# A change to a kernel

A Trainium2 kernel in raw Bass. Each change is traced through the code before it is run; then its result is given, and at the end why.

## The inputs

From the reference program:

~~~python
D_MODEL = 1024
BATCH = 1
SEQ = 256
DEPTH = 2
HEAD_DIM = 64
N_MIXERS = 2
DSW_GROUPS = ((128, 1), (512, 4), (2048, 16))
DSW_N_GROUPS = len(DSW_GROUPS)
DSW_HEADS_PER_GROUP = D_MODEL // (2 * HEAD_DIM)
DSW_HEADS = DSW_N_GROUPS * DSW_HEADS_PER_GROUP
DSW_OUT_WIDTH = DSW_HEADS_PER_GROUP * HEAD_DIM
MOBA_HEADS = D_MODEL // HEAD_DIM
MOBA_BLOCK = 256
MOBA_TOPK = 3
MOBA_Q_CHUNK = 32
D_FF = 4 * D_MODEL
REL_BUCKETS = 32
REL_MAX_DISTANCE = 2048
BIAS_HEADS = max(DSW_HEADS, MOBA_HEADS)
N_A_LAYERS = (DEPTH + 1) // 2
N_B_LAYERS = DEPTH // 2
EPS = 1e-6
NEG = -1e30
SCALE = HEAD_DIM ** -0.5
N_META = 16
N_Q_HEADS = 8
N_KV_HEADS = 2
GROUP = N_Q_HEADS // N_KV_HEADS
ATTN_WIDTH = N_Q_HEADS * HEAD_DIM
KV_WIDTH = N_KV_HEADS * HEAD_DIM
WINDOW = 128
BLOCK = 128
CONV_CH = D_MODEL // 2
CONV_WIDTH = 31
N_BUCKETS = 32
MAX_DISTANCE = 128
D_FF_2 = 2816
N_EXPERTS = 8
TOP_K = 2
D_EXPERT = 1408
N_DENSE = (DEPTH + 1) // 2
N_MOE = DEPTH // 2
ALPHA = (2 * DEPTH) ** 0.25
def setup_inputs(seed=0):
    out = dict(first_inputs(seed))
    for name, value in second_inputs(seed + 1).items():
        if name != "x":
            out[name + "_2"] = value
    return out
def setup_inputs(seed=0):
    import zlib
    import numpy as np
    out = dict(_drawn_inputs(seed))
    spreads = {}
    factors = {'norm_mix': 3.956,
     'a_q_gain': 8.0,
     'a_k_gain': 8.0,
     'b_q_gain': 8.0,
     'b_k_gain': 8.0,
     'conv_b_2': 4.421,
     'conv_ln_g_2': 6.049,
     'conv_ln_b_2': 8.0,
     'sinks_2': 8.0,
     'rel_bias_2': 2.677}
    for name, (base, spread) in spreads.items():
        noise = np.random.default_rng([zlib.crc32(name.encode()), seed]).standard_normal(out[name].shape)
        drawn = base * np.exp(spread * noise) if base else spread * noise
        out[name] = __import__('jax').numpy.asarray(drawn.astype(out[name].dtype))
    for name, factor in factors.items():
        out[name] = (out[name] * factor).astype(out[name].dtype)
    return out
~~~

## The kernel

This version passes the check below. Parts that the changes do not touch are left out, as marked.

~~~python
import math
from contextlib import ExitStack
import numpy as np
import concourse.bass as bass
from concourse import mybir
F32 = mybir.dt.float32
F32R = mybir.dt.float32r
I32 = mybir.dt.int32
ALU = mybir.AluOpType
ACT = mybir.ActivationFunctionType
AX = mybir.AxisListType.X
P = 128
D = 1024
KD = D // P
S = 256
# ... lines 16 to 78 left out
    def of(self, sem, key=0):
        return self.handle(sem), self.value.get((sem, key), 0) if self.dry else self.value[sem, key]
# ... lines 81 to 98 left out
class Wait:
    def __init__(self, eng):
        self.eng, self.seen = eng, {}
    def wait_ge(self, sem, value):
        if value > self.seen.get(sem.name, 0):
            self.eng.wait_ge(sem, value)
            self.seen[sem.name] = value
# ... lines 106 to 137 left out
def model_kernel(nc, w_d, x_d, meta_d, small_d, const_d, look_d, tab1_d, tab2_d, out_d):
    bias_d = nc.dram_tensor("bias_scratch", (56, JB), F32, kind="Internal").ap()
    ctx = ExitStack()
    with ctx:
# ... lines 142 to 152 left out
        RES = sb("res", [P, KD, T])
# ... lines 154 to 325 left out
        def tensor_program(w, pe):
# ... lines 327 to 888 left out
                    for tt in range(2):
                        pe.transpose(PS[b][:, tt * P:(tt + 1) * P], mine[:, tt, :].bitcast(F32), ident)
                    for tt in range(2):
                        ins = pe.matmul(PS[b][:, 256:257], mine[:, tt, :].bitcast(F32), cm[:, tt, x:x + 1], start=tt == 0, stop=tt == 1)
                    ins.then_inc(*m.inc("group_sp", ("select", x)))
                def scatter(x, js):
                    k = x % 2
                    for j in js:
                        b, old = bank(("scatter", x, j), ("added", (x, j)))
                        vacant(old)
                        w.wait_ge(*m.of("expert_low", (x, j // 2)))
                        for i in range(2):
                            o = k * 1024 + (2 * j + i) * P
                            pe.matmul(PS[b][:, i * S:(i + 1) * S], OH[:, o:o + P], SX[k][:, :], start=True, stop=False)
                            ins = pe.matmul(PS[b][:, i * S:(i + 1) * S], OL[:, o:o + P], SX[k][:, :], start=False, stop=True)
                        ins.then_inc(*m.inc("group_sp", ("scatter", x, j)))
                for x in range(8):
                    k, j = x % 2, x // 2
                    mine = slice(k * P, (k + 1) * P)
                    def between(gi, late):
                        if x == 0 and (gi, late) == (0, 0):
                            select(0)
                        if x > 0 and gi == 0:
                            scatter(x - 1, (2, 3) if late else (0, 1))
                        if x < 7 and (gi, late) == (1, 0):
                            select(x + 1)
                        if x < 6 and (gi, late) in ((1, 1), (2, 0)):
                            gather(j + 1, k * 2 + gi - 1, "group_sp")
                    def operand(kt):
                        w.wait_ge(*m.of("gathered_high", (j, kt)))
                        w.wait_ge(*m.of("gathered_low", (j, kt)))
                    turn = gate_up("sp", x, 1, lambda kt, i: GH[j % 2][:, kt, mine], lambda kt, i: GL[j % 2][:, kt, mine], operand, None,
                                   between)
                    down("sp", x, 1, lambda kt, i: SHH[k][:, kt, :], lambda kt, i: SHL[k][:, kt, :],
                         lambda g, kt: turn() if (g, kt) == (1, 0) else None, lambda g, i: [("expert_out", (x, g))])
                scatter(7, range(4))
            def every_token():
                def operand(kt):
                    w.wait_ge(*m.of("again_high", kt))
                    w.wait_ge(*m.of("again_low", kt))
                for x in range(8):
                    k = x % 2
                    turn = gate_up("et", x, 2, xh_t, xl_t, operand, None, lambda gi, late: None)
                    turn()
                    down("et", x, 2, lambda kt, i: EHH[k][:, kt, i * P:(i + 1) * P], lambda kt, i: EHL[k][:, kt, i * P:(i + 1) * P],
                         lambda g, kt: None, lambda g, i: [("summed", (x, g, i))])
                for tt in range(2):
                    for g in range(2):
                        b, old = bank(("back", tt, g), ("back_added", (tt, g)))
                        vacant(old)
                        w.wait_ge(*m.of("summed", (7, g, tt)))
                        for c in range(4):
                            ins = pe.transpose(PS[b][:, c * P:(c + 1) * P], ACC[:, tt, (g * 4 + c) * P:(g * 4 + c + 1) * P], ident)
                        ins.then_inc(*m.inc("group_et", ("back", tt, g)))
            def last_norm(tag, sem, keys):
                b, old = bank((tag, "last_mean"))
                vacant(old)
                for kt in range(KD):
                    w.wait_ge(*m.of(sem, keys[kt // 2]))
                    ins = pe.matmul(PS[b][:, 0:S], ones, RES[:, kt, M:T], start=kt == 0, stop=kt == KD - 1)
                ins.then_inc(*m.inc("last_sum", "mean"))
                b, old = bank((tag, "last_var"))
                vacant(old)
                for kt in range(KD):
                    w.wait_ge(*m.of("last_sq", kt // 2))
                    ins = pe.matmul(PS[b][:, 0:S], ones, SQ[:, kt, M:T], start=kt == 0, stop=kt == KD - 1)
                ins.then_inc(*m.inc("last_sum", "var"))
            warm_up(5)
            mixer(0)
            ffn_block(0)
            mixer(1)
            ffn_block(1)
            last_sums("f1", "mean_e")
            mix_layer(0, "mean_e")
            dense()
            mix_layer(1, "n2")
            route()
# ... lines 966 to 972 stand in the diff
            with w.eng.Else():
                every_token()
                m.other_arm("last_sum")
                last_norm("et", "back_added", [(1, 1)] * 4)
        class Splits:
            def __init__(self, split):
                self.at, self.made, self.split, self.held = 0, 0, split, False
            def enter(self, u):
                while self.made < min(u + NW, N_UNITS) and not self.held:
                    self.split(self.made)
                    self.made += 1
            def hold(self):
                self.held = True
            def go_on(self):
                self.held = False
                self.enter((self.at - 1) // UT)
            def one_ahead(self):
                self.split(self.made)
                self.made += 1
            def take(self, n):
                if self.at % UT == 0:
                    self.enter(self.at // UT)
                self.at += n
            def run(self, n):
                self.take(n)
                if self.at // UT > (self.at - n) // UT and self.at < N_UNITS * UT:
                    self.enter(self.at // UT)
        def unit_event(u):
            return "group", ("unit", u)
        def scalar_program(w, act):
            arm = ["group"]
            def first_half():
                w.wait_ge(*m.of("first_in"))
                act.activation(WH[0][:, 0:HALF], stg[0][:, 0:HALF], ACT.Copy).then_inc(*m.inc("first_high", 0))
            def second_half():
                w.wait_ge(*m.of("w_in0", 0))
                act.activation(WH[0][:, HALF:], stg[0][:, HALF:], ACT.Copy).then_inc(*m.inc("w_high", 0))
                sp.made = 1
            def split(u):
                w.wait_ge(*m.of(f"w_in{u % NS}", u))
                if u >= NW:
                    w.wait_ge(*m.of("group" if u - NW < MOE_UNIT else arm[0], ("unit", u - NW)))
                act.activation(WH[u % NW][:, :], stg[u % NS][:, :], ACT.Copy).then_inc(*m.inc("w_high", u))
            sp = Splits(split)
            def walk(NT, KT, evac=None):
                for nt in range(NT):
                    for kt in range(KT):
                        sp.take(1)
                    if evac is not None:
                        evac(nt)
            def walk_late(NT, KT, evac):
                for nt in range(NT):
                    sp.at += KT
                    evac(nt)
                    sp.enter((sp.at - 1) // UT)
            def bank(key):
                return PS[m.bank.get(key, 0)]
            def rms_high(gname, l, kt, st):
                high = XF[:, kt, 0, :] if gname == "nffn" else XH[:, kt, M:T]
                act.activation(high, RES[:, kt, M:T], ACT.Copy, scale=small(gname, l * 8 + kt)).then_inc(*m.inc("x_high", (st, kt)))
            def turn_pair(tag, a, i, j):
                n = len(j["chunks"])
                for g in range(0, n, 4):
                    nc = min(4, n - g)
                    w.wait_ge(*m.of("group", ("turn", tag, i, g)))
                    if i >= 3:
                        w.wait_ge(*m.of("group", ("pair", tag, (i - 3) // 2 * 2 + 1)))
                    act.activation(a["PT"][i % 3][:, g:g + nc, :].rearrange("p a b -> p (a b)"),
                                   bank(("turn", tag, i, g))[:, 0:nc * P], ACT.Copy).then_inc(*m.inc("turned_p", (tag, i, g)))
            def mixer(l):
                c, a, jobs = MIXER[l], mix1[l], JOBS1[l]
                plan, rest = PLAN1[l]
                D, st, n = c["deep"], f"m{l}", len(JOBS1[l])
                rst = st6[:, 1, 0:2]
                def step(i):
                    if D <= i < n + D:
                        turn_pair(st, a, i - D, jobs[i - D])
# ... lines 1050 to 1297 left out
            def residual(kts, scale, bias):
                for kt in kts:
                    w.wait_ge(*m.of("resid_y", kt))
                    act.activation(RES[:, kt, M:T], YT[kt % 4], ACT.Identity, bias=bias(kt), scale=scale).then_inc(*m.inc("resid", kt))
# ... lines 1302 to 1314 left out
                        act.activation(XTH[:, tt, sl], ZT[:, tt, sl], ACT.Copy).then_inc(*m.inc("xt_high", (tt, q)))
                    if q == 0:
                        w.wait_ge(*m.of("top_gap"))
                        act.activation(s1[:, :, 3:4], s1[:, :, 4:5], ACT.Exp).then_inc(*m.inc("top_exp", 0))
                for kt in range(0, KD, 2):
                    take_out(0, kt, "group")
                    gathered_high(0, kt)
                    gathered_high(0, kt + 1)
            def gate_up(tag, x, nT, HH, between, prev):
                pend = []
                def turn():
                    while pend:
                        gi, n0, nn, i = pend.pop(0)
                        w.wait_ge(*m.of(f"group_{tag}", ("ht", x, gi, i)))
                        if x >= 2:
                            w.wait_ge(*m.of(f"group_{tag}", ("down", x - 2, 1, nT - 1)))
                        act.activation(HH[:, n0:n0 + nn, i * P:(i + 1) * P],
                                       bank((tag, "ht", x, gi, i))[:, 0:nn * P].rearrange("p (a b) -> p a b", a=nn),
                                       ACT.Copy).then_inc(*m.inc(f"h_high_{tag}", (x, gi, i)))
                for gi, (n0, nn) in enumerate(GU):
                    for up in range(2):
                        for kt in range(KD):
                            sp.run(nn)
                        if up == 0:
                            turn()
                            between(gi, 0)
                    for i in range(nT):
                        j = i if nT == 2 else gi % 2
                        w.wait_ge(*m.of(f"group_{tag}", ("gu", x, gi, 0, i)))
                        if j in prev:
                            w.wait_ge(*m.of(f"hidden_{tag}", prev[j]))
                        act.activation(mtmp[j][:, 0:nn * P], bank((tag, "gu", x, gi, 0, i))[:, 0:nn * P],
                                       ACT.Silu).then_inc(*m.inc(f"gate_{tag}", (x, gi, i)))
                        prev[j] = (x, gi, i)
                        pend.append((gi, n0, nn, i))
                    between(gi, 1)
                return turn
            def sparse():
                prev = {}
                def select(x):
                    k, b = x % 2, bank(("select", x))
                    w.wait_ge(*m.of("group_sp", ("select", x)))
                    if x >= 2:
                        w.wait_ge(*m.of("group_sp", ("scatter", x - 2, 3)))
                    act.activation(SX[k][:, :], b[:, 0:256], ACT.Copy).then_inc(*m.inc("slots_copied", x))
                    act.activation(CO[:, k:k + 1], b[:, 256:257], ACT.Copy).then_inc(*m.inc("slots_out", x))
                for x in range(8):
                    k = x % 2
                    def between(gi, late):
                        if x == 0 and (gi, late) == (0, 0):
                            select(0)
                        if x == 0 and gi < 2:
                            residual(range(4 * gi + 2 * late, 4 * gi + 2 * late + 2), ALPHA, lambda kt: AB[:, kt:kt + 1])
                        if x < 7 and (gi, late) == (1, 0):
                            select(x + 1)
                        if x < 6 and (gi, late) in ((1, 1), (2, 0)):
                            gather(x // 2 + 1, k * 2 + gi - 1)
                    turn = gate_up("sp", x, 1, SHH[k], between, prev)
                    for g, kt in DOWN:
                        if (g, kt) == (1, 0):
                            turn()
                        sp.take(4)
                        if kt < 10:
                            continue
                        w.wait_ge(*m.of("group_sp", ("down", x, g, 0)))
                        w.wait_ge(*m.of("slots_out", x))
                        if x >= 1:
                            w.wait_ge(*m.of("expert_low", (x - 1, g)))
                        act.activation(OF[:, g * 512:(g + 1) * 512], bank(("sp", "down", x, g, 0))[:, :], ACT.Copy,
                                       scale=CO[:, k:k + 1]).then_inc(*m.inc("expert_out", (x, g)))
                        w.wait_ge(*m.last("expert_out"))
                        if x >= 2:
                            w.wait_ge(*m.of("group_sp", ("scatter", x - 2, 3)))
                        act.activation(OH[:, k * 1024 + g * 512:k * 1024 + (g + 1) * 512], OF[:, g * 512:(g + 1) * 512],
                                       ACT.Copy).then_inc(*m.inc("expert_high", (x, g)))
            def every_token():
                prev = {}
# ... lines 1392 to 1397 stand in the diff
                    turn()
                    for _ in DOWN:
                        sp.take(4)
            w.wait_ge(*m.of("seed"))
            act.activation(st6[:, 5, 62:63], st6[:, 5, 61:62], ACT.Copy).then_inc(*m.step("table"))
            w.wait_ge(*m.of("small_in"))
            mixer(0)
            ffn_block(0)
            mixer(1)
            ffn_block(1)
            split_norm("mean_e", "embb", 0)
            mix_layer(0)
            split_norm("n10", "ln1b", 0)
            dense()
            split_norm("n2", "ln2b", 0)
            mix_layer(1)
            route()
# ... lines 1415 to 1421 stand in the diff
            sp.at, sp.made, w.seen = state[0], state[1], dict(state[2])
            m.count["w_high"] = sp.made
            with w.eng.Else():
                arm[0] = "group_et"
                m.other_arm("resid")
                every_token()
                m.other_arm("last_sq", "last_guess", "last_out")
                last_norm()
        def vector_program(w, vec):
            def first_half():
                w.wait_ge(*m.of("first_high"))
                vec.tensor_tensor(WL[0][:, 0:HALF], stg[0][:, 0:HALF], WH[0][:, 0:HALF].bitcast(F32),
                                  ALU.subtract).then_inc(*m.inc("first_low", 0))
            def second_half():
                w.wait_ge(*m.of("w_high", 0))
                vec.tensor_tensor(WL[0][:, HALF:], stg[0][:, HALF:], WH[0][:, HALF:].bitcast(F32),
                                  ALU.subtract).then_inc(*m.inc("w_low_v", 0))
                sp.made = 1
            def split(u):
                w.wait_ge(*m.of("w_high", u))
                n = VW if u >= MOE_UNIT else UT * P
                vec.tensor_tensor(WL[u % NW][:, 0:n], stg[u % NS][:, 0:n], WH[u % NW][:, 0:n].bitcast(F32),
                                  ALU.subtract).then_inc(*m.inc("w_low_v", u))
            sp = Splits(split)
            def walk(NT, KT, evac=None):
                for nt in range(NT):
                    for kt in range(KT):
                        sp.take(1)
                    if evac is not None:
                        evac(nt)
            def walk_late(NT, KT, evac):
                for nt in range(NT):
                    sp.at += KT
                    evac(nt)
                    sp.enter((sp.at - 1) // UT)
            def bank(key):
                return PS[m.bank.get(key, 0)]
            def rsqrt(a, r, tmp, sem, key):
                vec.tensor_scalar(tmp.bitcast(I32), a.bitcast(I32), 1, None, ALU.logical_shift_right).then_inc(*m.step("v_step"))
                w.wait_ge(*m.last("v_step"))
                vec.tensor_scalar(r.bitcast(I32), tmp.bitcast(I32), -1.0, MAGIC, ALU.mult, ALU.add).then_inc(*m.step("v_step"))
                for n in range(3):
                    w.wait_ge(*m.last("v_step"))
                    vec.tensor_tensor(tmp, r, r, ALU.mult).then_inc(*m.step("v_step"))
                    w.wait_ge(*m.last("v_step"))
                    vec.scalar_tensor_tensor(tmp, tmp, -0.5, a, ALU.mult, ALU.mult).then_inc(*m.step("v_step"))
                    w.wait_ge(*m.last("v_step"))
                    ins = vec.scalar_tensor_tensor(r, tmp, 1.5, r, ALU.add, ALU.mult)
                    if n < 2:
                        ins.then_inc(*m.step("v_step"))
                ins.then_inc(*m.inc(sem, key))
            def token_stats(name, tiles, dst, scale, eps):
                for i, (c, n) in enumerate(tiles):
                    w.wait_ge(*m.of("group", (name, "sum", i)))
                    vec.tensor_scalar(dst[0:n, i:i + 1], bank((name, "sum", i))[0:n, 0:1], scale, eps, ALU.mult,
                                      ALU.add).then_inc(*m.inc("stat", (name, i)))
                w.wait_ge(*m.last("stat"))
            def rms_low(gname, l, kt, st):
                w.wait_ge(*m.of("x_high", (st, kt)))
                high, low = (XF[:, kt, 0, :], XF[:, kt, 1, :]) if gname == "nffn" else (XH[:, kt, M:T], XL[:, kt, M:T])
                vec.scalar_tensor_tensor(low, RES[:, kt, M:T], small(gname, l * 8 + kt), high.bitcast(F32), ALU.mult,
                                         ALU.subtract).then_inc(*m.inc("x_low", (st, kt)))
            def mixer(l):
                c, a, jobs = MIXER[l], mix1[l], JOBS1[l]
                plan, rest = PLAN1[l]
                D, st, n = c["deep"], f"m{l}", len(JOBS1[l])
                ssq, rr, rtmp = st6[:, 3, :], st6[:, 4, :], st6[:, 5, :]
                def step(i):
                    if i < n:
                        j = jobs[i]
                        nk, bias, L, z = j["nk"], j["add"], a["L"][i % D], a["z"][:, i % (D + 2), :]
                        nm = z[:, 0:1]
                        nb = bias.shape[1]
                        wd = nk // nb
                        w.wait_ge(*m.of(f"bias_in{l}", 2 if l == 0 else 0))
                        so_far = HUGE
                        for s0 in range(0, nb, 512 // wd):
                            s1 = min(nb, s0 + 512 // wd)
# ... lines 1500 to 1576 left out
                    vec.tensor_tensor(RES[:, nt, M:T], RES[:, nt, M:T], bank((f"wo{l}", nt))[:, 0:S], ALU.add).then_inc(*m.inc("res", (st, nt)))
# ... lines 1578 to 1615 left out
                    vec.tensor_tensor(RES[:, nt, M:T], RES[:, nt, M:T], XC[:, nt, M:T], ALU.add).then_inc(*m.inc("res", (st, nt)))
# ... lines 1617 to 1862 left out
            def take_out(j, kt, sem):
                q = kt // 4 * 2 + 1
                w.wait_ge(*m.of(sem, ("gather", j, q)))
                if j == 1:
                    w.wait_ge(*m.of("resid", KD - 1))
# ... lines 1868 to 1884 left out
            def residual(kts):
                for kt in kts:
                    y = YT[kt % 4]
                    if kt >= 4:
                        w.wait_ge(*m.of("resid", kt - 4))
# ... lines 1890 to 2013 left out
            def sparse():
                prev = {}
                def scatter(x, js):
                    for j in js:
# ... lines 2018 to 2021 left out
                        else:
                            w.wait_ge(*m.of("resid", 2 * j + 1))
                        vec.tensor_tensor(r, r, bank(("scatter", x, j))[:, :].rearrange("p (a b) -> p a b", a=2),
                                          ALU.add).then_inc(*m.inc("added", (x, j)))
                gates("sp")
                w.wait_ge(*m.of("mean", "n11"))
                for x in range(8):
                    k = x % 2
                    def between(gi, late):
                        if x == 0 and gi < 2:
                            residual(range(4 * gi + 2 * late, 4 * gi + 2 * late + 2))
                        if x > 0 and gi == 0:
                            scatter(x - 1, (2, 3) if late else (0, 1))
                        if x < 6 and k == 0 and gi == 0:
                            choose(x + 2 + late)
                        if x < 6 and (gi, late) in ((1, 1), (2, 0)):
                            gather(x // 2 + 1, k * 2 + gi - 1)
                    turn = gate_up("sp", x, 1, SHH[k], SHL[k], between, prev)
                    for g, kt in DOWN:
                        if (g, kt) == (1, 0):
                            turn()
                        sp.take(4)
                        if kt < 10:
                            continue
                        o = slice(k * 1024 + g * 512, k * 1024 + (g + 1) * 512)
                        w.wait_ge(*m.of("expert_high", (x, g)))
                        vec.tensor_tensor(OL[:, o], OF[:, g * 512:(g + 1) * 512], OH[:, o].bitcast(F32),
                                          ALU.subtract).then_inc(*m.inc("expert_low", (x, g)))
                scatter(7, range(4))
            def every_token():
                prev = {}
                gates("et")
                w.wait_ge(*m.of("mean", "n11"))
                residual(range(KD))
                for kt in range(KD):
                    w.wait_ge(*m.of("again_high", kt))
                    vec.tensor_tensor(XL[:, kt, :], RES[:, kt, :], XH[:, kt, :].bitcast(F32), ALU.subtract).then_inc(*m.inc("again_low", kt))
                    w.wait_ge(*m.of("again_low", kt))
                    w.wait_ge(*m.of("group", ("xt", 1, 1)))
                    vec.tensor_scalar(RES[:, kt, M:T], RES[:, kt, M:T], ALPHA, None, ALU.mult).then_inc(*m.inc("res_scaled", kt))
                for x in range(8):
                    turn = gate_up("et", x, 2, EHH[x % 2], EHL[x % 2], lambda gi, late: None, prev)
                    turn()
                    for g, kt in DOWN:
                        sp.take(4)
                        if kt < 10:
                            continue
                        for tt in range(2):
                            r, c = ACC[:, tt, g * 512:(g + 1) * 512], cm[:, tt, x:x + 1]
                            w.wait_ge(*m.of("group_et", ("down", x, g, tt)))
                            if x == 0:
                                w.wait_ge(*m.of("combine_et"))
                                vec.tensor_scalar(r, bank(("et", "down", x, g, tt))[:, :], c, None, ALU.mult).then_inc(*m.inc("summed", (x, g, tt)))
                            else:
                                w.wait_ge(*m.of("summed", (x - 1, g, tt)))
                                vec.scalar_tensor_tensor(r, bank(("et", "down", x, g, tt))[:, :], c, r, ALU.mult,
                                                         ALU.add).then_inc(*m.inc("summed", (x, g, tt)))
                w.wait_ge(*m.last("res_scaled"))
                for tt in range(2):
                    for g in range(2):
                        r = RES[:, g * 4:g * 4 + 4, M + tt * P:M + (tt + 1) * P]
                        w.wait_ge(*m.of("group_et", ("back", tt, g)))
                        vec.tensor_tensor(r, r, bank(("back", tt, g))[:, :].rearrange("p (a b) -> p a b", a=4),
                                          ALU.add).then_inc(*m.inc("back_added", (tt, g)))
            vec.memset(st6[:, 5, 61:62], 1.0).then_inc(*m.inc("seed", 0))
            w.wait_ge(*m.of("small_in"))
            w.wait_ge(*m.of("x_in"))
            mixer(0)
            ffn_block(0)
            mixer(1)
            ffn_block(1)
            split_norm("mean_e", "embg", "embb", 0)
            w.wait_ge(*m.of("taps_scaled"))
            mix_layer(0, "mean_e")
            split_norm("n10", "ln1g", "ln1b", 0)
            dense()
            split_norm("n2", "ln2g", "ln2b", 0)
            w.wait_ge(*m.of("group", "gains"))
            vec.tensor_copy(GB, bank("gains")[:, 0:17]).then_inc(*m.inc("gains_out", 0))
            mix_layer(1, "n2")
            route()
# ... lines 2103 to 2109 stand in the diff
            m.count["w_low_v"] = sp.made
            with w.eng.Else():
                m.other_arm("resid_y")
                every_token()
                m.other_arm("last_centred", "last_v", "last_step", "last_y")
                last_norm("et")
        def gpsimd_program(w, pool):
            def split(u):
                if u < MOE_UNIT:
                    return
                w.wait_ge(*m.of("w_high", u))
                pool.tensor_tensor(WL[u % NW][:, VW:], stg[u % NS][:, VW:], WH[u % NW][:, VW:].bitcast(F32),
                                   ALU.subtract).then_inc(*m.inc("w_low_g", u))
            sp = Splits(split)
            def walk(NT, KT, evac=None):
                for nt in range(NT):
                    for kt in range(KT):
                        sp.take(1)
                    if evac is not None:
                        evac(nt)
            def square(kt, st):
                pool.tensor_tensor(SQ[:, kt, M:T], RES[:, kt, M:T], RES[:, kt, M:T], ALU.mult).then_inc(*m.inc("x_sq", (st, kt)))
                if kt > 0:
                    w.wait_ge(*m.of("x_sq", (st, kt)))
                    if kt > 1:
                        w.wait_ge(*m.last("squares_added"))
                    pool.tensor_tensor(SQ[:, 0, M:T], SQ[:, 0, M:T], SQ[:, kt, M:T], ALU.add).then_inc(*m.inc("squares_added", (st, kt)))
                if kt == KD - 1:
                    m.also("squares_added", st)
            def toeplitz(dst, row, heads, at, n, rows, name, part):
                src = bass.AP(bias_d.tensor, row * JB + at - (rows - 1), [[1, rows], [JB, heads], [1, n]])
                pool.dma_start(dst, src).then_inc(*m.dma(name, part))
            def mixer(l):
                c, a, jobs = MIXER[l], mix1[l], JOBS1[l]
                plan, rest = PLAN1[l]
                D, st = c["deep"], f"m{l}"
                def step(i):
                    if 1 <= i <= len(jobs) - 2:
                        L = a["L"][(i - 1) % D][:, 0:jobs[i - 1]["nk"]]
                        w.wait_ge(*m.of("recip", (st, i - 1)))
                        pool.tensor_scalar(L, L, a["z"][:, (i - 1) % (D + 2), 4:5], None, ALU.mult).then_inc(*m.inc("shares", (st, i - 1)))
                if l == 0:
                    w.wait_ge(*m.of("w_low_v", 0))
                    pool.tensor_tensor(SQ[:, 0:4, M:T], RES[:, 0:4, M:T], RES[:, 0:4, M:T], ALU.mult).then_inc(*m.inc("x_sq", st))
                for bi, (gi, kind) in enumerate(c["order"]):
                    for kt in range(KD):
                        sp.take(2)
                        if (bi, kt) in plan:
                            step(plan[bi, kt])
                    if kind < 2:
                        for tt in range(2):
                            i = kind * 2 + tt
                            w.wait_ge(*m.of("raw", (l, gi, kind, tt)))
                            if gi >= 1:
                                w.wait_ge(*m.of("head_sum", (l, gi - 1, kind, tt)))
                            w.wait_ge(*m.of("rstd", st))
                            pool.tensor_tensor(sqr[i], raw[i], raw[i], ALU.mult).then_inc(*m.inc("raw_sq", (l, gi, kind, tt)))
                    if l == 0 and bi == 3:
                        for i, (n, row) in enumerate(((8, 0), (8, 8), (8, 16), (16, 24), (8, 40), (8, 48))):
                            w.wait_ge(*m.of("bias_row", i))
                            pool.dma_start(bias_d[row:row + n, :], BUF[i][0:n, :]).then_inc(*m.dma("bias_kept", i))
                        w.wait_ge(*m.of("bias_kept", 5))
                        for g3 in range(3):
                            toeplitz(a["BT"][:, g3 * 8:(g3 + 1) * 8, :], g3 * 8, 8, 127, S, P, "bias_in0", g3)
                    if l == 1 and bi == 0:
                        w.wait_ge(*m.of("group", ("y0", KD - 1)))
                        toeplitz(a["BT"][:, :, :], 24, 16, 127, S, P, "bias_in1", 0)
                for i in rest:
                    step(i)
                walk(KD, c["HG"] // 2)
            def ffn_block(l):
                a, st = ffn[l], f"f{l}"
                for kt in range(KD):
                    w.wait_ge(*m.of("res", (f"m{l}", kt)))
                    square(kt, st)
                def evac(nt):
                    t, u = a["t"][nt % 3], a["u"][nt % 3]
                    w.wait_ge(*m.of("relu", (l, nt)))
# ... lines 2188 to 2190 left out
                walk(32, KD, evac)
                def feed(nt):
                    w.wait_ge(*m.of("res", (st, nt)))
                    w.wait_ge(*m.of("group", (st, "sq")))
                    square(nt, "m1")
                walk(KD, 32, feed if l == 0 else lambda nt: running("f1", "mean_e", nt))
            def running(stage, name, nt):
                if nt in range(1, KD - 1):
                    w.wait_ge(*m.of("res", (stage, nt)))
                    if nt == 1:
                        if stage == "f1":
                            w.wait_ge(*m.of("meta_in"))
                        if stage != "f1":
                            w.wait_ge(*m.of("rstd", "n2" if name == "n11" else {"n10": "mean_e", "n2": "n10"}[name]))
                    else:
                        w.wait_ge(*m.last("res_added"))
                    pool.tensor_tensor(RS, RES[:, 0, :] if nt == 1 else RS, RES[:, nt, :], ALU.add).then_inc(*m.inc("res_added", (name, nt)))
                for kt in SHIFTED.get(nt, ()):
                    if 0 < kt < KD - 1:
                        w.wait_ge(*m.of("shifted_sq", (name, kt)))
                        w.wait_ge(*m.last("sq_added"))
                        pool.tensor_tensor(SQ[:, 0, :], SQ[:, 0, :], SQ[:, kt, :], ALU.add).then_inc(*m.inc("sq_added", (name, kt)))
                if nt == {"n10": KD - 3, "n11": 3}.get(name, KD - 2):
                    sp.hold()
                if nt == KD - 1 and name != "n11":
                    sp.go_on()
            def mix_layer(l):
                a, jobs, tag, done = mix2[l], JOBS2[l], f"b{l}", [0]
                def step(i):
                    if i < len(jobs):
                        j, z = jobs[i], a["z"][:, i % (DEEP + 2), :]
                        L = a["L"][i % DEEP][0:j["nq"], 1:1 + j["nk"]]
                        w.wait_ge(*m.of("recip", (tag, i)))
                        pool.tensor_scalar(L, L, z[0:j["nq"], 4:5], None, ALU.mult).then_inc(*m.inc("shares", (tag, i)))
                def evac(nt):
                    if nt >= FIRST_STEP:
                        for _ in range(2):
                            if done[0] < len(jobs) + BEHIND:
                                step(done[0])
                                done[0] += 1
                w.wait_ge(*m.of("group", ("y1", KD - 1) if l == 0 else ("dn", KD - 1)))
                pool.memset(a["HC"][:, :, 0:30], 0.0).then_inc(*m.inc("pad_zero", l))
                pool.memset(a["KT"][:, 0:1], 0.0).then_inc(*m.inc("key_zero", l))
                pool.tensor_copy(a["BB"][0][:, :, 0], small("sinks", l * 8, 8)).then_inc(*m.inc("sink_in", (l, 0)))
                pool.tensor_copy(a["BB"][1][:, :, 0], small("sinks", l * 8, 8)).then_inc(*m.inc("sink_in", (l, 1)))
                pool.tensor_copy(a["BM"][:, :, 0], small("sinks", l * 8, 8)[0:M]).then_inc(*m.inc("sink_in", l))
                toeplitz(a["BB"][1][:, :, 1 + M:1 + T], 40, 8, 127, S, P, f"band_in{l}", 0)
                toeplitz(a["BB"][1][:, :, 1:1 + M], 48, 8, 271 - 144, M, P, f"band_in{l}", 1)
                toeplitz(a["BB"][0][:, :, 1 + M:1 + M + P], 40, 8, 127 + P, P, P, f"band_in{l}", 2)
                toeplitz(a["BB"][0][:, :, 1:1 + M], 48, 8, 271 - 16, M, P, f"band_in{l}", 3)
                toeplitz(a["BM"][:, :, 1:1 + M], 48, 8, 271, M, M, f"band_in{l}", 4)
                walk(30, KD, evac)
                walk(KD, 4)
                walk(KD, 4)
                walk(KD, KD, lambda nt: running(f"o{l}", f"n1{l}", nt))
            def experts():
                for x in range(8):
                    for n0, nn in GU:
                        for kt in range(2 * KD):
                            sp.run(nn)
                    for kt in range(22):
                        sp.take(4)
            w.wait_ge(*m.of("x_in"))
            pool.dma_start(T1[:, :], tab1_d).then_inc(*m.dma("tab1_in"))
            pool.dma_start(T2[:, :], tab2_d).then_inc(*m.dma("tab2_in"))
            pool.dma_start(LOOK[:, :], look_d).then_inc(*m.dma("look_in"))
            pool.dma_start(RES[:, :, 0:M], meta_d).then_inc(*m.dma("meta_in"))
            mixer(0)
            ffn_block(0)
            mixer(1)
            ffn_block(1)
            mix_layer(0)
            walk(44, KD)
            walk(KD, 22, lambda nt: running("d", "n2", nt))
            mix_layer(1)
            w.wait_ge(*m.of("top_gap"))
            sp.go_on()
# ... lines 2268 to 2274 stand in the diff
            with w.eng.Else():
                experts()
        def sync_program(w, sync):
            sync.dma_start(SM[:, :], small_d).then_inc(*m.dma("small_in"))
            sync.dma_start(RES[:, :, M:T], x_d).then_inc(*m.dma("x_in"))
            sync.dma_start(stg[0][:, 0:HALF], w_d[0][:, 0:HALF]).then_inc(*m.dma("first_in"))
            sync.dma_start(stg[0][:, HALF:], w_d[0][:, HALF:]).then_inc(*m.dma("w_in0", 0))
            for u in range(1, N_UNITS):
                if u == 2:
                    sync.dma_start(CS[:, :], const_d).then_inc(*m.dma("consts_in"))
                if u >= NS:
                    w.wait_ge(*m.of("w_high", u - NS))
                    w.wait_ge(*m.of("w_low_v", u - NS))
                    if u - NS >= MOE_UNIT:
                        w.wait_ge(*m.of("w_low_g", u - NS))
                sync.dma_start(stg[u % NS][:, :], w_d[u]).then_inc(*m.dma(f"w_in{u % NS}", u))
            for j in range(4):
                w.wait_ge(*m.of("last_out", 2 * j + 1))
                sync.dma_start(out_d[:, 2 * j:2 * j + 2, :], RES[:, 2 * j:2 * j + 2, M:T]).then_inc(*m.dma("out_kept", j))
            w.wait_ge(*m.of("out_kept", 3))
        dry = Dry()
        for program in (tensor_program, scalar_program, vector_program, gpsimd_program, sync_program):
            program(Wait(dry), dry)
        m.restart()
        block = ctx.enter_context(nc.Block())
        @block.sync
        def _(eng):
            sync_program(Wait(eng), nc.sync)
        @block.gpsimd
        def _(eng):
            gpsimd_program(Wait(eng), nc.gpsimd)
        @block.scalar
        def _(eng):
            scalar_program(Wait(eng), nc.scalar)
        @block.vector
        def _(eng):
            vector_program(Wait(eng), nc.vector)
        @block.tensor
        def _(eng):
            tensor_program(Wait(eng), nc.tensor)
def feature_tiles(w):
    k, n = w.shape
    return w.reshape(k // P, P, n // P, P).transpose(2, 0, 1, 3).reshape(-1, P, P)
def head_tiles(w, groups, mixer):
    k, n = w.shape
    t = w.reshape(k // P, P, 3, groups, 2, 2, P)
    return np.concatenate([t[:, :, kind, mixer["groups"][gi][1], mixer["groups"][gi][2]].transpose(0, 2, 1, 3).reshape(-1, P, P)
                           for gi, kind in mixer["order"]])
def token_tiles(w):
    k, n = w.shape
    t = w.reshape(k // P, P, n // 512, 4, P).transpose(2, 0, 3, 1, 4)
    return np.concatenate([t[g, kt] for g, kt in DOWN])
def gate_up_tiles(a, b):
    parts = []
    for n0, n1 in ((0, 4), (4, 8), (8, 11)):
        for w in (a, b):
            t = w[:, n0 * P:n1 * P]
            parts.append(t.reshape(KD, P, n1 - n0, P).transpose(0, 2, 1, 3).reshape(-1, P, P))
    return np.concatenate(parts)
def paired_tiles(a, b):
    k, n = a.shape
    return np.stack([feature_tiles(a).reshape(n // P, k // P, P, P), feature_tiles(b).reshape(n // P, k // P, P, P)],
                    axis=1).reshape(-1, P, P)
def weight_stream(i):
    parts = [head_tiles(i["a_w_qkv"][0], 3, MIXER[0]), feature_tiles(i["a_w_o"][0]),
             feature_tiles(i["ffn_w1"][0]), feature_tiles(i["ffn_w2"][0]),
             head_tiles(i["b_w_qkv"][0], 2, MIXER[1]), feature_tiles(i["b_w_o"][0]),
             feature_tiles(i["ffn_w1"][1]), feature_tiles(i["ffn_w2"][1])]
    heads = np.arange(512).reshape(2, 4, 64).transpose(1, 0, 2).reshape(-1)
    for l in range(2):
        w = i["w_in_2"][l]
        parts += [paired_tiles(w[:, 1280:1792], w[:, 768:1280]), feature_tiles(w[:, heads]), feature_tiles(w[:, 512:768]),
                  feature_tiles(w[:, 1792:])]
        parts += [feature_tiles(i["w_attn_proj_2"][l][heads]), feature_tiles(i["w_conv_proj_2"][l]), feature_tiles(i["w_out_2"][l])]
        if l == 0:
            parts += [paired_tiles(i["ffn_w_gate_2"][0], i["ffn_w_up_2"][0]), feature_tiles(i["ffn_w_down_2"][0])]
        else:
# ... lines 2352 to 2387 left out
~~~

## The check

Each version is built for the chip and then run in the instruction-level simulator with its race detector on. The run must end, and the outputs must be finite and agree with the reference within bounds. A version can fail by a data race, a semaphore race, a deadlock, NaN or inf, wrong values, a read of memory that it has not written, or a refusal by the build. The simulator fills memory that was never written with NaN and refuses most reads of bytes that still belong to an earlier tile.

## Change 1, to the kernel above

~~~diff
--- before.py
+++ after.py
@@ -966,7 +966,7 @@
             w.wait_ge(*m.of("count_in"))
             few = w.eng.value_load(CNI[0:1, 0:1])
             state = (list(line), list(frees), at[0], dict(w.seen))
-            with w.eng.If(few <= P):
+            with w.eng.If(few <= 0):
                 sparse()
                 last_norm("sp", "added", [(7, j) for j in range(4)])
             line[:], frees[:], at[0], w.seen = state[0], state[1], state[2], dict(state[3])
@@ -1392,6 +1392,7 @@
                 w.wait_ge(*m.of("chosen", 1))
                 residual(range(KD), 1.0, lambda kt: small("ln1b", KD + kt))
                 for kt in range(KD):
+                    w.wait_ge(*m.of("resid", kt))
                     act.activation(XH[:, kt, :], RES[:, kt, :], ACT.Copy).then_inc(*m.inc("again_high", kt))
                 for x in range(8):
                     turn = gate_up("et", x, 2, EHH[x % 2], lambda gi, late: None, prev)
@@ -1415,7 +1416,7 @@
             w.wait_ge(*m.of("count_in"))
             few = w.eng.value_load(CNI[0:1, 0:1])
             state = (sp.at, sp.made, dict(w.seen))
-            with w.eng.If(few <= P):
+            with w.eng.If(few <= 0):
                 arm[0] = "group_sp"
                 sparse()
                 last_norm()
@@ -2103,7 +2104,7 @@
             w.wait_ge(*m.of("count_in"))
             few = w.eng.value_load(CNI[0:1, 0:1])
             state = (sp.at, sp.made, dict(w.seen))
-            with w.eng.If(few <= P):
+            with w.eng.If(few <= 0):
                 sparse()
                 last_norm("sp")
             sp.at, sp.made, w.seen = state[0], state[1], dict(state[2])
@@ -2268,7 +2269,7 @@
             w.wait_ge(*m.of("count_in"))
             few = w.eng.value_load(CNI[0:1, 0:1])
             state = (sp.at, sp.made, dict(w.seen))
-            with w.eng.If(few <= P):
+            with w.eng.If(few <= 0):
                 experts()
             sp.at, sp.made, w.seen = state[0], state[1], dict(state[2])
             m.count["w_low_g"] = sp.made - MOE_UNIT
~~~

### Trace

1. Hunks in order.
- Tensor program: the branch test on `CNI[0:1, 0:1]` goes from `few <= P` to `few <= 0`.
- Scalar `every_token`: `w.wait_ge(*m.of("resid", kt))` is added before the `XH[:, kt, :]` copy.
- Scalar, vector and gpsimd programs: the same constant changes. No shape, buffer or bank changes.

2. Do all engines take the same arm? Four programs load the same `CNI` word after `count_in`, and all four use the same new constant. The sync program has no branch and streams the same units for either arm. If the word is the largest load of an expert, as the test against P=128 suggests, it is positive with 256 tokens, so all four run Else. Its producer is left out.

3. What does the added wait do? `residual(range(KD), ...)` has ScalarE write `RES[:, kt, M:T]` with inc `("resid", kt)`; the copy then reads `RES[:, kt, :]` on the same engine. For kt=0 seven other activations intervene, for kt=7 none. The wait orders each trip on its own write. `Wait` drops only values already seen, and a dropped wait is already met.

4. Can that wait hang? ScalarE needs `("resid_y", kt)` for kt 0..7. VectorE makes y 0..3 freely and y 4..7 after `("resid", kt - 4)`. The order y0, resid0, y4, resid4 has no cycle. All eight residuals are issued before the first added wait, so resid 7 is reached. The first arm's increments do not run, and `m.other_arm("resid")` and `m.other_arm("resid_y")` are called for the two counters that `residual` reuses. The body of `other_arm` is left out.

5. VectorE in Else, kt=0: `again_high` 0 is awaited, so XH 0 is complete and, through the new wait, RES 0 as well. XL 0 = RES - XH. Then `again_low` 0 is awaited before RES is scaled in place by ALPHA. Is ScalarE still reading RES 0? No, `again_high` is that read's completion. Trips 3 and 7 repeat this with their own kt. The PE transposes are covered by `("xt", 1, 1)`.

6. Does ScalarE overwrite XH while PE still reads it? It waits `("chosen", 1)`, and in route it has drained the xt banks and, through `take_out`, the gather. The router's matmul reads feed the choice. The deciding lines of route are left out; what is printed shows no open read.

7. PE in Else: `operand(kt)` waits `again_high` and `again_low` before xh_t and xl_t. `EHH[k]` is rewritten at x>=2 after `("down", x - 2, 1, 1)`, the last down group with nT=2. `mtmp[j]` is rewritten after `hidden_et` prev[j]. Both names use `group_et` or `_et` semaphores of their own, so sparse increments do not mix in.

8. Weight ring: `arm[0] = "group_et"` makes the scalar split wait for the Else arm's unit event when u - NW >= MOE_UNIT. VectorE and gpsimd wait on `w_high` u, which follows it. `sp.at`, `sp.made` and `w.seen` are restored, and the `w_high`, `w_low_v` and `w_low_g` counts are reset to the units made before the branch. gpsimd runs `experts()` in both arms.

9. ACC: x=0 writes `summed` (0,g,tt) after `combine_et`; x=1..7 wait `(x - 1, g, tt)` before the in-place add. PE transposes after `summed` (7,g,tt). With tt 0..1 and g 0..1, each bank takes four 128-column blocks, 512 fp32 = 2 KiB.

10. Final add: `res_scaled` last is awaited, then `back`; the r view is four kt by 128 tokens, matching the bank. `last_norm("et")` waits `("back_added", (1, 1))`, the last of four increments on one queue. The last_* counters are named in `other_arm` on all three engines that increment them. Could `v_step` counts from the skipped arm leak? `gates` and `choose` are left out, so nothing printed shows that.

11. Values: the sparse arm forms ALPHA*y + AB. Else forms y + ln1b, uses that as expert input, multiplies by ALPHA and adds the cm-weighted expert outputs. Those agree if AB holds ALPHA*ln1b. Computing every expert for all tokens with its combine weight gives the same sum. Meta columns of RES go into XH too, but only M:T is output.

12. Weighing: no fault is certain. The riskiest access is ScalarE's read of RES right after its own write, closed by `w.wait_ge(*m.of("resid", kt))`. Left over is the chance of a hidden fault in the formerly idle arm, either a counter or an overlap of EHH or ACC with other buffers. The forecast is a slower version that passes.

Verdict before the run: it passes the check (chance of passing: 77 in 100).

### Result

The version passed the check.

## Why change 1 passed

A near version failed with a data race:

~~~text
RaceCondition: Single-core race (core 0)
READ(res) without proper synchronization with prior op WRITE(res) which is Activation instruction #1024, but this READ is only synchronized with Activation instructions through #1023.
Prior Instruction I-5228 : ACT Activation wait:S[s_resid_y]>=10 out=[dt.float32@res_set+1104:[[2176, 128], [1, 256]]] in=[dt.float32@sq_set:[[2176, 128], [1, 256]], dt.float32@small_set+76:[[468, 128], [1, 1]], 1, 0] func=ActivationFunctionType.Identity  update:S[s_resid]++1
[cut]
~~~

From that version to this one:

~~~diff
--- before.py
+++ after.py
@@ -1393,4 +1393,5 @@
                 residual(range(KD), 1.0, lambda kt: small("ln1b", KD + kt))
                 for kt in range(KD):
+                    w.wait_ge(*m.of("resid", kt))
                     act.activation(XH[:, kt, :], RES[:, kt, :], ACT.Copy).then_inc(*m.inc("again_high", kt))
                 for x in range(8):
~~~

The scalar program's branch now tests `few <= 0`, and the result fits a run of `every_token()`. There `residual(range(KD), 1.0, ...)` writes all eight `RES[:, kt, M:T]`, and the next loop reads `RES[:, kt, :]` on the same engine. The line that keeps this right is `w.wait_ge(*m.of("resid", kt))`.

The near version lacks only that line. Its message names the write: output at `res_set+1104` with partition step 2176. Over KD = 8 that is 272 per kt, and 1104 = 4 × 272 + 16, so kt = 4. The Identity function, scale 1 and a bias from `small_set` match the `residual` call of `every_token`. The reader is not named; it is likely the `XH[:, 4, :]` copy.

Kt 4 is first because VectorE runs `w.wait_ge(*m.of("resid", kt - 4))` before y 4 to 7. When ScalarE has waited for y 7, it is therefore ordered after residual 3, hence "through #1023". Residuals 4 to 7 had no such path.

The rule that decides comes from the message: a same-engine read needs synchronization with the prior write, and issue order does not give it. The Trainium skill likewise says that VectorE's DRAIN does not make a same-engine read-after-write safe, and reports a stale ScalarE accumulator operand. The missing wait on a chip: not run.

The trace in hindsight. The forecast was right. Step 3 decided it, by pairing each `RES` write with the copy of the same kt and the new wait; step 12 named that access as the riskiest.

Step 3 is false in "for kt=7 none": between residual 7 and copy 7 stand copies 0 to 6, seven activations, the same count as for kt=0. Step 4 quotes the `kt - 4` wait but does not see that it already ordered kt 0 to 3, so only 4 to 7 depended on the added line.

Steps 2, 6 and 10 rested partly on left-out lines (the producer of `CNI`, route, `gates` and `choose`), and step 11 assumed the content of `AB`. For this input the pass settles the doubts on values, on counters and on overlap of buffers in the arm that ran.

To carry over. When a change sends the run into another arm of a branch, check each same-engine read there for a wait on its own producer. A wait through another engine's buffer reuse, here `kt - 4`, may cover only the first trips.
